# Two-layer attention, spatial-gating and gated-recurrence model with final norm

A Trainium2 kernel in raw Bass, and a series of changes to it. Each change is traced through the code, then its result is given.

The kernel runs `DEPTH` = 2 layers over 512 tokens as a stream of projection jobs, `JOBS`, which the compute engines walk in the same order. Weights are loaded raw, ACT copies them to a high part `WHI`, and Pool and DVE each subtract to form one half of the low part `WLO`, which lies on the same bytes as `RAW`; PE then multiplies in three terms. A prologue transposes x, scales it into `HH` and `HL`, sums its squares and builds the rotary tables. Within a layer ACT and DVE empty the PSUM banks and run the branch steps hung on `phase[n]`, and Pool does side subtractions. Counting semaphores order the engines, and Pool clears the per-layer ones and raises `layer_go` between layers.

## The inputs

The reference program's inputs, by name, type and shape:

~~~text
x: float32 [1, 512, 1024]
positions: int32 [1, 512]
w_in: float32 [2, 1024, 7936]
b_merge: float32 [2, 3, 1024]
w_branch: float32 [2, 3, 512, 1024]
w_out: float32 [2, 1024, 1024]
norm_g: float32 [2, 1024]
final_g: float32 [1024]
attn_sinks: float32 [2, 8]
sp_w: float32 [2, 8, 128, 128]
sp_b: float32 [2, 8, 128]
sp_ln_g: float32 [2, 512]
sp_ln_b: float32 [2, 512]
hgrn_lb: float32 [2, 512]
hgrn_norm_g: float32 [2, 512]
~~~

## The kernel

This version passes the check below. Parts that the changes do not touch are left out, as marked.

~~~python
from contextlib import ExitStack
import numpy as np
import concourse.bass as bass
from concourse import mybir
DEPTH, T, D = 2, 512, 1024
P = 128
KT = D // P
TB = T // P
A_HEADS, HD = 8, 64
EPS = 1e-6
ROPE_THETA = 10000.0
MASK_VALUE = -1e30
AQ, AK, AV, AG, BU, BV, BG, CQ, CF, CI, CG, MG = (
    int(v) for v in np.cumsum([0, 512, 128, 128, 512, 512, 512, 512, 512, 512, 512, 512]))
UC = 256
KB = 1024
UNITS = ([("q", 0), ("q", 1), ("k", 0), ("v", 0)]
         + [(k, p) for p in range(2) for k in ("cf", "cq", "ci")]
         + [("bv", 0), ("bv", 1), ("ag", 0), ("ag", 1), ("bu", 0), ("bu", 1)]
         + [("bg", 0), ("bg", 1), ("cg", 0), ("cg", 1)]
         + [(k, p * 3 + n) for p in range(4) for n in range(3) for k in ("merge", "mix")]
         + [("out", o) for o in range(4)])
NU = len(UNITS)
JOBS = [(u, t) for u in range(NU) for t in range(1 if UNITS[u][0] in ("k", "v") else 2)]
NJ = len(JOBS)
KIND = [UNITS[u][0] for u, _ in JOBS]
FIRST = {UNITS[u]: n for n, (u, t) in enumerate(JOBS) if t == 0}
JOBS_TO = [max(n for n, (v, _) in enumerate(JOBS) if v == u) + 1 for u in range(NU)]
BY_VECTOR = ("cf", "cq", "ag", "bu", "bg", "cg", "merge", "mix", "out")
EVAC_NO = []
for _k in KIND:
    _e = "v" if _k in BY_VECTOR else "a"
    EVAC_NO.append((_e, 1 + sum(e == _e for e, _ in EVAC_NO)))
SG_JOBS = [n for n in range(NJ) if KIND[n] in ("ag", "bu", "bg", "cg")]
GATE_JOBS = [n for n in SG_JOBS if KIND[n] != "bu"]
BRANCH = {"ag": 0, "bg": 1, "cg": 2}
LEVELS = 7
DIAG = (12, 24)
LATE = {0: 2, 1: 2, 3: 4, 4: 5}
ROPE_AT = (2, 3, 3, 4, 5)
E_POOL, E_VEC, E_OUT = (3, 7), (0, 1, 2, 4, 5, 6), (0, 1, 2, 3, 4, 5, 7, 6)
NJP = 3
WB, RB = 2, 3
assert NU % WB == 0 and NU % RB == 0
def constants():
    c = np.zeros((P, P + 16 * LEVELS + 8), np.float32)
    masks = c[:, P:P + 16 * LEVELS].view(np.uint8)
    c[:, 0:P] = np.eye(P)
    for lev in range(LEVELS):
        s = 64 >> lev
# ... lines 51 to 56 left out
    c[:, o] = np.tile(freq, P // (HD // 2))
    c[:, o + 1] = np.where(np.arange(P) % HD < HD // 2, -2.0, 2.0)
    return c
def build(nc, x, positions, w_in, b_merge, w_branch, w_out, norm_g, final_g, attn_sinks, sp_w, sp_b,
          sp_ln_g, sp_ln_b, hgrn_lb, hgrn_norm_g, consts, out):
    f32, f32r, i32 = mybir.dt.float32, mybir.dt.float32r, mybir.dt.int32
    ALU = mybir.AluOpType
    ACT = mybir.ActivationFunctionType
    AX = mybir.AxisListType.X
    SCALE = HD ** -0.5
    NC_ = consts.shape[1]
    ctx = ExitStack()
    with ctx:
        base = [-(-nc.sbuf_base // 32) * 32]
        def region(kib):
            at = base[0]
            base[0] += int(kib * KB)
            return at
        def at(name, shape, offset, dt=f32):
            return nc.alloc_sbuf_tensor_at(name, shape, dt, offset=offset)
        XT = at("xT", [P, KT, T], region(16))
        HH = at("h_hi", [P, KT, T], r_hh := region(16), f32r)
        HL = at("h_lo", [P, KT, T], region(16), f32r)
        r_raw = region(8 * RB)
        RAW = at("w_raw", [P, RB, KT * UC], r_raw)
        WLO = at("w_lo", [P, RB, KT * UC], r_raw, f32r)
        WHI = at("w_hi", [P, WB, KT * UC], region(8 * WB), f32r)
        r_brh, r_brl = region(24), region(24)
        BRH = at("branch_hi", [P, 3, 4, T], r_brh, f32r)
        BRL = at("branch_lo", [P, 3, 4, T], r_brl, f32r)
        OX = at("branch_out", [P, 3, 4, T], r_brh)
        r_ob, r_oc3 = r_brh + 8 * KB, r_brh + 22 * KB
        SPW = at("sp_w_rows", [P, 8, P], r_ob)
        LNG = at("ln_g", [P, T], r_ob + 4 * KB)
        LNB = at("ln_b", [P, T], r_ob + 6 * KB)
        SPB = at("sp_b_rows", [P, 4, P], r_oc3)
        PR = at("probs", [P, 2, TB, P], r_brl)
        VF = at("v_a_features", [P, T], r_brl)
        VA = at("v_a", [P, TB, P], r_brl + 4 * KB)
        KP = at("k_rot", [P, T], r_brl + 6 * KB)
        BC = [at(f"decay_cum{p}", [P, 2, T], r_brl + (8 + 8 * p) * KB) for p in range(2)]
        KK = [at(f"key_c{p}", [P, 2, T], r_brl + (12 + 8 * p) * KB) for p in range(2)]
        r_scr = region(40)
        YH = at("y_hi", [P, KT, T], r_scr, f32r)
        YL = at("y_lo", [P, KT, T], r_scr + 16 * KB, f32r)
        GM = at("merge_gate", [P, 2, 2, T], r_scr + 32 * KB)
        XTOK = at("x_tokens", [P, TB, D], r_scr)
        QP = at("q_rot", [P, 4, T], r_scr)
        GV = at("gelu_v", [P, TB, T], r_scr)
        PT = at("probsT", [P, 2, T], r_scr + 8 * KB)
        WT = at("sp_wT", [P, 8, P], r_scr + 8 * KB)
        QC = [at(f"query_c{p}", [P, 2, T], r_scr + (12 + 4 * p) * KB) for p in range(2)]
        VC = at("v_c", [P, TB, T], r_scr + 20 * KB)
        XL = [at(f"level_ops{b}", [P, 2 * T], r_scr + (28 + 4 * b) * KB) for b in range(2)]
        KHT = at("k_hatT", [P, 2, 3, P], r_scr + 36 * KB)
        VB = at("v_a_even", [P, TB, P], r_scr + 36 * KB)
        E = [at(f"decay{b}", [P, 2 * T], region(4)) for b in range(2)]
        SS = at("sum_sq", [P, T], base[0] - 2 * KB)
        QS = at("q_halves_swapped", [P, 3, T], base[0] - 8 * KB)
        r_at = region(4)
        AT = at("attnT", [P, 2, T], r_at)
        R1 = at("rope_cos", [P, T], r_at)
        R2 = at("rope_sin", [P, T], r_at + 2 * KB)
        TP = at("product", [P, 2, T], r_at)
        ST = at("state", [P, 2, 3, P], region(3))
        r_sg = region(4)
        SG = at("gate", [P, 2, T], r_sg)
        QR = at("q_raw", [P, 3, T], r_sg)
        TT = at("full", [P, 2, T], region(4))
        CST = at("consts", [P, NC_], region(NC_ * 4 / KB))
        ONE = at("ones", [P, P], region(0.5))
        RS = at("rstd", [P, T], region(2))
        COS = at("cos", [P, T], region(2))
        SIN = at("sin", [P, T], region(2))
# ... lines 131 to 134 left out
        VL = small[:, 0:96].rearrange("p (l c) -> p l c", l=2)
        VC48 = small[:, 96:144]
        SK, NSK = small[:, 152:160], small[:, 160:168]
        MX = small[:, 168:172]
        NM = small[:, 172:180].rearrange("p (b t) -> p b t", b=2)
        SM = small[:, 180:188].rearrange("p (b t) -> p b t", b=2)
        ES = small[:, 188:196].rearrange("p (b t) -> p b t", b=2)
        DN = small[:, 196:200]
        RD = small[:, 200:204]
        BS = small[:, 204:228].rearrange("p (b s) -> p b s", b=4)
        MV = small[:, 228:236].rearrange("p (b s) -> p b s", b=4)
        RL = small[:, 236:240]
        EP = small[:, 240:241]
        PIH = small[:, 241:242]
        RT = small[:, 242:246]
        VR = at("vec_rows", [96, P], r_brl)
        LBT = at("lb_work", [P, 64], r_brl + 1 * KB)
        POSI = at("pos_int", [P, T], r_brh, i32)
        ANG = at("angle", [P, T], r_brh + 2 * KB)
        TRN = at("turns", [P, T], r_brh + 4 * KB)
        SH = at("sin_half", [P, T], r_brh + 6 * KB)
        CH = at("cos_half", [P, T], r_brh + 8 * KB)
        OUT = at("out_tokens", [P, TB, D], r_hh)
        FGB = at("final_g_rows", [P, D], r_hh + 16 * KB)
        ID = CST[:, 0:P]
        FREQ, SIGN2 = (CST[:, P + 16 * LEVELS + c:P + 16 * LEVELS + c + 1] for c in (0, 1))
        def mask(lev):
            return CST[:, P + 16 * lev:P + 16 * (lev + 1)].bitcast(mybir.dt.uint8)
# ... lines 163 to 165 left out
        PJ = [ctx.enter_context(nc.psum_tensor(f"pj{b}", [P, T], f32)) for b in range(NJP)]
        M = [ctx.enter_context(nc.psum_tensor(f"mx{b}", [P, T], f32)) for b in range(5)]
        def sem(name):
            return ctx.enter_context(nc.semaphore(name))
        layer_sems = []
        def lsem(name):
            layer_sems.append(sem(name))
            return layer_sems[-1]
# ... lines 174 to 206 left out
        xg_hi, xg_lo = sem("xg_hi"), sem("xg_lo")
        first_hi, first_lo, first_lo_vec = sem("first_hi"), sem("first_lo"), sem("first_lo_vec")
        ss_ready = sem("ss_ready")
        x_in = [sem(f"x_in{j}") for j in range(KT // 2)]
        vec_in, cst_in, pos_in = sem("vec_in"), sem("cst_in"), sem("pos_in")
        fill_done, xT_done, xT_evac = sem("fill_done"), sem("xT_done"), sem("xT_evac")
        pro_step = sem("pro_step")
        p_half = sem("p_half")
        p_vec, p_act, p_sq, p_ss = sem("p_vec"), sem("p_act"), sem("p_sq"), sem("p_ss")
        vecT_done, p_diff, p_exp, p_trig, p_sin = sem("vecT_done"), sem("p_diff"), sem("p_exp"), sem("p_trig"), sem("p_sin")
        fg_in = sem("fg_in")
        e_sum, e_rstd, e_tr, e_scaled = (sem(n) for n in ("e_sum", "e_rstd", "e_tr", "e_scaled"))
        e_evac, e_evac_pool, out_sent = sem("e_evac"), sem("e_evac_pool"), sem("out_sent")
        def out_bank(n):
            return (M[0:4] + PJ + M[4:])[n]
        def bank_of(n):
            return M[n] if n < 2 else PJ[n % NJP]
        def evacuated(eng, n):
            which, value = EVAC_NO[n]
            eng.wait_ge(act_evac if which == "a" else vec_evac, value)
        def unit_loads(layer, u):
            kind, i = UNITS[u]
            def w(col, n):
                return w_in[layer, :, col:col + n].rearrange("(k p) c -> p k c", p=P)
# ... lines 231 to 250 left out
            return [(buf, w(c0 + i * UC, UC))]
        def part(buf, u, half):
            kind = UNITS[u][0]
            kn, cn = (4 if kind == "mix" else KT), (P if kind in ("k", "v") else UC)
            return buf.rearrange("p (k c) -> p k c", c=UC)[:, half * kn // 2:(half + 1) * kn // 2, 0:cn]
        LOADS = [4 if kind in ("q", "ag") else 2 if kind == "mix" and i % 3 == 0 else 1 for kind, i in UNITS]
        def loaded(u):
            return 16 * sum(LOADS[v] for v in range(RB, u + 1) if v % RB == u % RB)
        def load_weights(eng, layer, u):
            for dst, src in unit_loads(layer, u):
                eng.dma_start(dst, src).then_inc(first_in[u], 16)
        def x_bank(k):
            return (M[2:] + PJ)[k % 6]
        block = ctx.enter_context(nc.Block())
        @block.sync
        def _(sp):
            sp.dma_start(CST[:, :], consts[:, :]).then_inc(cst_in, 16)
            for j in range(KT // 2):
                c = slice(2 * j * P, 2 * (j + 1) * P)
                sp.dma_start(XTOK[:, :, c], x[0, :, c].rearrange("(b p) d -> p b d", p=P)).then_inc(x_in[j], 16)
                if j == 0:
                    load_weights(sp, 0, 0)
            for u in range(1, RB):
                load_weights(sp, 0, u)
            sp.wait_ge(p_trig, 1)
            with sp.Fori(0, DEPTH) as layer:
                sp.wait_ge(layer_go, layer + 1)
# ... lines 278 to 294 left out
            sp.wait_ge(xg_lo, (DEPTH + 1) * KT)
            sp.dma_start(FGB[:, :], final_g.partition_broadcast(P)).then_inc(fg_in, 16)
            for n in E_OUT:
                half, tb = divmod(n, TB)
# ... lines 299 to 306 left out
        def _(pe):
            pe.wait_ge(cst_in, 16)
            for k in range(KT):
                if k % 2 == 0:
                    pe.wait_ge(x_in[k // 2], 16)
                if k >= 6:
                    pe.wait_ge(xT_evac, k - 5)
                for tb in range(TB):
                    last = pe.transpose(x_bank(k)[:, tb * P:(tb + 1) * P], XTOK[:, tb, k * P:(k + 1) * P], ID)
                last.then_inc(xT_done, 1)
                if k == 1:
                    pe.wait_ge(vec_in, 16 * 4)
                    pe.transpose(M[0][:, 0:80], VR[0:80, :], CST[0:80, 0:80]).then_inc(vecT_done, 1)
            pe.wait_ge(fill_done, 1)
            def operands(n):
                u, t = JOBS[n]
                kind, i = UNITS[u]
                wh = WHI[:, u % WB, :].rearrange("p (k c) -> p k c", c=UC)
                wl = WLO[:, u % RB, :].rearrange("p (k c) -> p k c", c=UC)
                if kind == "mix":
                    return bank_of(n), wh, wl, BRH[:, i % 3], BRL[:, i % 3], 4
                if kind == "out":
                    return bank_of(n), wh, wl, YH, YL, KT
                return bank_of(n), wh, wl, HH, HL, KT
            def claim(n, layer):
                u, t = JOBS[n]
                if t == 0 and u < 2:
                    pe.wait_ge(first_lo, 2 * layer + u + 1)
                    pe.wait_ge(first_lo_vec, 2 * layer + u + 1)
                elif t == 0:
                    pe.wait_ge(w_lo, u - 1)
                    pe.wait_ge(w_lo_vec, u - 1)
                if n >= NJP + 2:
                    evacuated(pe, n - NJP)
            def three(bank, wh, wl, ah, al, first, final):
                pe.matmul(bank, wh, ah, start=first, stop=False)
                pe.matmul(bank, wh, al, start=False, stop=False)
                return pe.matmul(bank, wl, ah, start=False, stop=final)
            def project_both(n, layer):
                claim(n, layer)
                claim(n + 1, layer)
                for k in range(KT):
                    if n == 0:
                        pe.wait_ge(xg_lo, layer * KT + k + 1)
                        if k == KT - 1:
                            pe.wait_ge(layer_go, layer + 1)
                    else:
                        pe.wait_ge(y_lo, k + 1)
                    for t in range(2):
                        bank, wh, wl, ah, al, kn = operands(n + t)
                        c = slice(t * P, (t + 1) * P)
# ... lines 358 to 361 left out
            def project(n, layer):
                claim(n, layer)
                u, t = JOBS[n]
                kind, i = UNITS[u]
                bank, wh, wl, ah, al, kn = operands(n)
                if kind in ("ci", "bv"):
                    for b in range(2):
                        tok = slice((2 * t + b) * P, (2 * t + b + 1) * P)
                        for k in range(KT):
                            last = three(bank[:, b * UC:(b + 1) * UC], ah[:, k, tok], al[:, k, tok],
                                         wh[:, k, :], wl[:, k, :], k == 0, k == KT - 1)
                    last.then_inc(pj_done, 1)
                    return
                if kind == "mix" and i < 3 and t == 0:
                    pe.wait_ge(br_lo, 4 * (i + 1))
                c = slice(t * P, (t + 1) * P)
                for k in range(kn):
                    last = three(bank[:, :], wh[:, k, c], wl[:, k, c], ah[:, k, :], al[:, k, :],
                                 k == 0, k == kn - 1)
                last.then_inc(pj_done, 1)
            def transpose_values():
                evacuated(pe, FIRST[("v", 0)])
                for tb in range(TB):
                    last = pe.transpose(M[2][:, tb * P:(tb + 1) * P], VF[:, tb * P:(tb + 1) * P], ID)
                last.then_inc(vT_done, 1)
# ... lines 387 to 475 left out
            def head_norm(p):
                pe.wait_ge(oc_evac, p + 1)
                for hh in range(2):
                    last = pe.matmul(M[3 + hh][:, :], ONE[:, :], AT[:, hh, :], start=True, stop=True)
                last.then_inc(ocn_done, 1)
            def transpose_spatial():
                pe.wait_ge(side_in, 16 * 6)
                pe.wait_ge(pT_evac, A_HEADS)
                for g in range(8):
                    last = pe.transpose(M[g // 4][:, (g % 4) * P:(g % 4 + 1) * P], SPW[:, g, :], ID)
                last.then_inc(wT_done, 1)
# ... lines 487 to 517 left out
            with pe.Fori(0, DEPTH) as layer:
                for n in range(NJ):
                    if n in (0, FIRST[("out", 0)]):
                        project_both(n, layer)
                    elif n not in (1, FIRST[("out", 0)] + 1):
                        project(n, layer)
                    if n == 0:
                        pe.wait_ge(xT_evac, KT)
                        pe.wait_ge(ss_ready, layer + 1)
                        pe.matmul(M[4][:, :], ONE[:, :], SS[:, :], start=True, stop=True)
                        for tb in range(TB):
                            last = pe.matmul(M[3][:, tb:tb + 1], SS[:, tb * P:(tb + 1) * P], ONE[:, 0:1],
                                             start=True, stop=True)
                        last.then_inc(norm_sum, 1)
# ... lines 532 to 534 left out
            for n in range(2 * TB):
                half, tb = divmod(n, TB)
                if n == TB:
                    pe.wait_ge(ss_ready, DEPTH + 1)
                    for b in range(TB):
                        last = pe.matmul(M[4][:, b:b + 1], SS[:, b * P:(b + 1) * P], ONE[:, 0:1],
# ... lines 541 to 551 left out
        def _(act):
            steps = [0]
            def chained(ins):
                steps[0] += 1
                ins.then_inc(act_step, 1)
                act.wait_ge(act_step, steps[0])
# ... lines 558 to 562 left out
            def scaled_hi(k, layer):
                return act.activation(HH[:, k, :], XT[:, k, :], ACT.Copy, scale=VL[:, layer, k:k + 1])
            def split_first(u, value):
                act.wait_ge(first_in[u], value)
                for half in range(2):
                    act.activation(part(WHI[:, u, :], u, half), part(RAW[:, u, :], u, half), ACT.Copy)\
                       .then_inc(first_hi, 1)
            act.wait_ge(p_vec, 1)
            for k in range(KT):
                if k == 2:
                    split_first(0, 16 * LOADS[0])
                act.wait_ge(xT_done, k + 1)
                act.activation(XT[:, k, :], x_bank(k)[:, :], ACT.Copy).then_inc(xT_evac, 1)
                act.wait_ge(xT_evac, k + 1)
                scaled_hi(k, 0).then_inc(xg_hi, 1)
            split_first(1, 16 * LOADS[1])
            act.wait_ge(fill_done, 1)
            act.wait_ge(p_half, 1)
            act.activation(SH[:, :], ANG[:, :], ACT.Sin)
            act.activation(CH[:, :], TRN[:, :], ACT.Sin, bias=PIH, scale=-1.0).then_inc(p_sin, 1)
            act.wait_ge(p_diff, 1)
            act.activation(LBT[:, 12:20], LBT[:, 4:12], ACT.Exp).then_inc(p_exp, 1)
            def rsqrt(dst, src, scale):
                chained(act.activation(dst, src, ACT.Ln, bias=EP, scale=scale))
                return act.activation(dst, dst, ACT.Exp, scale=-0.5)
# ... lines 588 to 597 left out
            def evac(n):
                u, t = JOBS[n]
                kind, i = UNITS[u]
                src = bank_of(n)[:, :]
                done = act_evac
                if kind in BY_VECTOR:
                    return
                act.wait_ge(pj_done, n + 1)
                if kind in ("q", "k"):
                    if n >= 3:
                        act.wait_ge(rope_done, n - 2)
                    for a in range(0, P, HD):
                        b, c = a + HD // 2, a + HD
                        act.activation(QS[a:b, n % 3, :], src[b:c], ACT.Copy)
                        act.activation(QS[b:c, n % 3, :], src[a:b], ACT.Copy)
                    act.activation(QR[:, n % 3, :], src, ACT.Copy).then_inc(done, 1)
                elif kind == "v":
                    act.activation(VF[:, :], src, ACT.Copy).then_inc(done, 1)
                else:
                    if kind == "bv" and i == 0 and t == 0:
                        act.wait_ge(scores_done, A_HEADS)
                    dst, fn = (VC, ACT.Copy) if kind == "ci" else (GV, ACT.Gelu_apprx_tanh)
                    for b in range(2):
                        tb = 2 * t + b
                        last = act.activation(dst[:, tb, i * UC:(i + 1) * UC], src[:, b * UC:(b + 1) * UC], fn,
                                              scale=RT[:, tb:tb + 1])
                    last.then_inc(done, 1)
            def values():
                act.wait_ge(vT_done, 1)
                for b in range(TB):
                    last = act.activation(VA[:, b, :], M[2][:, b * P:(b + 1) * P], ACT.Copy, scale=RT[:, b:b + 1])
                last.then_inc(va_ready, 1)
            def gate(n):
                s = SG_JOBS.index(n)
                evacuated(act, n)
                fn = ACT.Gelu_apprx_tanh if KIND[n] == "bu" else ACT.Silu
                act.activation(SG[:, s % 2, :], SG[:, s % 2, :], fn).then_inc(sg_ready, 1)
# ... lines 635 to 654 left out
            def probsT_out(i):
                act.wait_ge(pT_done, i + 1)
                if i >= 2:
                    act.wait_ge(pv_done, i - 1)
                act.activation(PT[:, i % 2, :], M[1][:, :], ACT.Copy).then_inc(pT_evac, 1)
            def forget(p):
                act.wait_ge(clamped, p + 1)
# ... lines 662 to 668 left out
            def decay_exp(p, lev):
                act.wait_ge(diff_done, (LEVELS + 1) * p + lev + 1)
                act.activation(E[lev % 2][:, :], E[lev % 2][:, :], ACT.Exp).then_inc(decay_ready, 1)
            def block_exp(p):
                act.wait_ge(diff_done, (LEVELS + 1) * (p + 1))
                act.wait_ge(ops_ready, LEVELS * (p + 1))
                act.activation(E[1][:, 0:6 * P], E[1][:, 0:6 * P], ACT.Exp)
                act.activation(E[0][:, :], BC[p][:, :, :].rearrange("p h t -> p (h t)"), ACT.Exp)\
                   .then_inc(decay_ready, 1)
# ... lines 678 to 685 left out
            def recurrent_evac(p):
                act.wait_ge(oc_done, p + 1)
                for hh in range(2):
                    act.activation(OX[:, 2, 2 * p + hh, :], M[3 + hh][:, :], ACT.Copy)
                    last = act.activation(AT[:, hh, :], M[3 + hh][:, :], ACT.Square)
                last.then_inc(oc_evac, 1)
            def head_rstd(p):
                act.wait_ge(ocn_done, p + 1)
                for hh in range(2):
                    last = act.activation(AT[:, hh, :], M[3 + hh][:, :], ACT.Ln, bias=EP, scale=1.0 / P)
                chained(last)
                act.activation(AT[:, :, :], AT[:, :, :], ACT.Exp, scale=-0.5).then_inc(oc_rstd, 1)
# ... lines 698 to 704 left out
            def ln_rsqrt():
                act.wait_ge(ln_stats, 1)
                rsqrt(RL, MV[:, :, 1], 1.0).then_inc(ln_rstd, 1)
            def branch_hi(n):
                gi = GATE_JOBS.index(n)
                act.wait_ge(gated, SG_JOBS.index(n) + 1)
                kind = KIND[n]
                ct = n - FIRST[(kind, 0)]
                act.activation(BRH[:, BRANCH[kind], ct, :], TT[:, gi % 2, :], ACT.Copy).then_inc(br_hi, 1)
            def y_high(m):
                act.wait_ge(y_full, m + 1)
                act.activation(YH[:, m, :], TT[:, m % 2, :], ACT.Copy).then_inc(y_hi, 1)
            def next_x(m):
                evacuated(act, FIRST[("out", 0)] + m)
                if m >= 2:
                    act.wait_ge(ss_added, m - 1)
                act.activation(TP[:, m % 2, :], XT[:, m, :], ACT.Square).then_inc(sq_ready, 1)
                scaled_hi(m, DEPTH - 1).then_inc(xg_hi, 1)
            def token_rstd():
                act.wait_ge(norm_sum, 1)
                act.activation(RT, M[3][:, 0:TB], ACT.Ln, bias=EP, scale=1.0 / D)
                chained(act.activation(RS[:, :], M[4][:, :], ACT.Ln, bias=EP, scale=1.0 / D))
                act.activation(RT, RT, ACT.Exp, scale=-0.5)
                act.activation(RS[:, :], RS[:, :], ACT.Exp, scale=-0.5).then_inc(rstd_ready, 1)
                act.wait_ge(rstd_ready, 1)
            phase = {n: [] for n in range(NJ + 4)}
            phase[1].append((token_rstd,))
            phase[FIRST[("v", 0)] + 3].append((values,))
            for i in range(A_HEADS):
                phase[10 + i].append((probsT_out, i))
                phase[8 + i].append((softmax_exp, i))
            for p, d in enumerate(DIAG):
                phase[FIRST[("cf", p)] + 2].append((forget, p))
                for lev in range(LEVELS):
# ... lines 739 to 783 left out
        def _(pool):
            pool.memset(ONE[:, :], 1.0)
            pool.memset(EP, EPS)
            pool.memset(PIH, float(np.pi / 2)).then_inc(fill_done, 1)
            pool.sem_inc(layer_go, 1)
            def sub(dst, full, hi):
                return pool.tensor_tensor(out=dst, in0=full, in1=hi.bitcast(f32), op=ALU.subtract)
            def split_lo(u):
                pool.wait_ge(w_hi, 2 * (u - 1) - 1)
                sub(part(WLO[:, u % RB, :], u, 0), part(RAW[:, u % RB, :], u, 0), part(WHI[:, u % WB, :], u, 0))\
                    .then_inc(w_lo, 1)
            def split_first(u, value):
                pool.wait_ge(first_hi, value)
                sub(part(WLO[:, u, :], u, 0), part(RAW[:, u, :], u, 0), part(WHI[:, u, :], u, 0))\
                    .then_inc(first_lo, 1)
            split_first(0, 1)
            for k in range(KT):
                pool.wait_ge(xT_evac, k + 1)
                if k >= 2:
                    pool.wait_ge(p_ss, k - 1)
                pool.tensor_tensor(out=TP[:, k % 2, :], in0=XT[:, k, :], in1=XT[:, k, :], op=ALU.mult)\
                    .then_inc(p_sq, 1)
            split_first(1, 3)
            def ln_affine():
                pool.wait_ge(side_in, 16 * 6)
                pool.wait_ge(ln_scaled, 1)
                pool.tensor_tensor(out=GV[:, :, :], in0=GV[:, :, :], op=ALU.mult,
                                   in1=LNG[:, :].unsqueeze(1).to_broadcast([P, TB, T])).then_inc(pool_step, 1)
                pool.wait_ge(pool_step, 1)
                pool.tensor_tensor(out=GV[:, :, :], in0=GV[:, :, :], op=ALU.add,
                                   in1=LNB[:, :].unsqueeze(1).to_broadcast([P, TB, T])).then_inc(gv_ready, 1)
            def branch_lo(n):
                gi = GATE_JOBS.index(n)
                pool.wait_ge(br_hi, gi + 1)
                kind = KIND[n]
                ct = n - FIRST[(kind, 0)]
                if kind == "bg" and ct == 0:
                    pool.wait_ge(oc_done, 1)
                if kind == "cg" and ct == 0:
                    pool.wait_ge(oc_done, 2)
                sub(BRL[:, BRANCH[kind], ct, :], TT[:, gi % 2, :], BRH[:, BRANCH[kind], ct, :]).then_inc(br_lo, 1)
            def y_low(m):
                pool.wait_ge(y_hi, m + 1)
                sub(YL[:, m, :], TT[:, m % 2, :], YH[:, m, :]).then_inc(y_lo, 1)
            phase = {n: [] for n in range(NJ + 4)}
            phase[23].append((ln_affine,))
# ... lines 830 to 833 left out
            with pool.Fori(0, DEPTH) as layer:
                for n in range(NJ + 4):
                    if n < NJ and n > 0 and JOBS[n][1] == 0 and JOBS[n][0] + 1 < NU:
                        split_lo(JOBS[n][0] + 1)
                    for f, *a in phase[n]:
                        f(*a)
                split_first(0, 4 * layer + 5)
                split_first(1, 4 * layer + 7)
                pool.drain()
                pool.wait_ge(layer_done, 4)
                pool.sem_clear(range(first_num, last_num + 1))
                pool.sem_inc(layer_go, 1)
            pool.wait_ge(fg_in, 16)
            for i, n in enumerate(E_POOL):
                half, tb = divmod(n, TB)
                c = slice(half * T, (half + 1) * T)
                pool.wait_ge(e_scaled, i + 1)
                pool.tensor_tensor(out=OUT[:, tb, c], in0=OUT[:, tb, c], in1=FGB[:, c], op=ALU.mult)\
                    .then_inc(e_evac_pool, 1)
        @block.vector
        def _(dve):
            steps = [0]
            def chained(ins):
                steps[0] += 1
                ins.then_inc(vec_step, 1)
                dve.wait_ge(vec_step, steps[0])
            psteps = [0]
            def pchain(ins):
                psteps[0] += 1
                ins.then_inc(pro_step, 1)
                dve.wait_ge(pro_step, psteps[0])
# ... lines 865 to 868 left out
            last.then_inc(p_vec, 1)
            pchain(dve.tensor_copy(LBT[:, 24:32], M[0][:, 72:80]))
            dve.wait_ge(p_vec, 1)
            L0, L1, mx = LBT[:, 24:28], LBT[:, 28:32], LBT[:, 0:4]
            pchain(dve.tensor_tensor(out=mx, in0=L0, in1=L1, op=ALU.max))
            dve.tensor_tensor(out=LBT[:, 4:8], in0=L0, in1=mx, op=ALU.subtract)
            dve.tensor_tensor(out=LBT[:, 8:12], in0=L1, in1=mx, op=ALU.subtract).then_inc(p_diff, 1)
            def angles():
                dve.wait_ge(pos_in, 16)
                dve.wait_ge(cst_in, 16)
                pchain(dve.tensor_copy(ANG[:, :], POSI[:, :]))
                pchain(dve.tensor_scalar(ANG[:, :], ANG[:, :], FREQ, None, ALU.mult))
                magic = 1.5 * 2.0 ** 23
                two_pi = 2.0 * np.pi
                c1 = 6.28125
                c2 = float(np.float32(np.round((two_pi - c1) * 2.0 ** 21) / 2.0 ** 21))
                c3 = float(np.float32(two_pi - c1 - c2))
                pchain(dve.tensor_scalar(TRN[:, :], ANG[:, :], float(1.0 / two_pi), magic, ALU.mult, ALU.add))
                pchain(dve.tensor_scalar(TRN[:, :], TRN[:, :], -magic, None, ALU.add))
                for c in (c1, c2, c3):
                    pchain(dve.scalar_tensor_tensor(out=ANG[:, :], in0=TRN[:, :], scalar=-c, in1=ANG[:, :],
                                                    op0=ALU.mult, op1=ALU.add))
                pchain(dve.tensor_scalar(ANG[:, :], ANG[:, :], 0.5, None, ALU.mult))
                dve.scalar_tensor_tensor(out=TRN[:, :], in0=ANG[:, :], scalar=-1.0, in1=ANG[:, :],
                                         op0=ALU.mult, op1=ALU.max).then_inc(p_half, 1)
            def scaled_lo(k, layer, value):
                dve.wait_ge(xg_hi, value)
                return dve.scalar_tensor_tensor(out=HL[:, k, :], in0=XT[:, k, :], scalar=VL[:, layer, k:k + 1],
                                                in1=HH[:, k, :].bitcast(f32), op0=ALU.mult, op1=ALU.subtract)
            def split_first(u, value):
                dve.wait_ge(first_hi, value)
                dve.tensor_tensor(out=part(WLO[:, u, :], u, 1), in0=part(RAW[:, u, :], u, 1),
                                  in1=part(WHI[:, u, :], u, 1).bitcast(f32), op=ALU.subtract).then_inc(first_lo_vec, 1)
            def square_added(k):
                dve.wait_ge(p_sq, k + 1)
                if k == 0:
                    dve.tensor_copy(SS[:, :], TP[:, 0, :]).then_inc(p_ss, 1)
                    return
                dve.wait_ge(p_ss, k)
                add = dve.tensor_tensor(out=SS[:, :], in0=SS[:, :], in1=TP[:, k % 2, :], op=ALU.add)
                add.then_inc(ss_ready if k == KT - 1 else p_ss, 1)
            for k in range(KT):
                if k == 2:
                    angles()
                    split_first(0, 2)
                scaled_lo(k, 0, k + 1).then_inc(xg_lo, 1)
                if k >= 2:
                    square_added(k - 2)
            square_added(KT - 2)
            square_added(KT - 1)
            split_first(1, 4)
            dve.wait_ge(p_exp, 1)
            e0, e1, sm, p0, p1 = (LBT[:, c:c + 4] for c in (12, 16, 32, 36, 40))
            pchain(dve.tensor_tensor(out=sm, in0=e0, in1=e1, op=ALU.add))
            pchain(dve.reciprocal(sm, sm))
            pchain(dve.tensor_tensor(out=p0, in0=e0, in1=sm, op=ALU.mult))
            pchain(dve.tensor_tensor(out=p1, in0=e1, in1=sm, op=ALU.mult))
            pchain(dve.tensor_tensor(out=p1, in0=p0, in1=p1, op=ALU.add))
            pchain(dve.tensor_tensor(out=VL[:, 0, 36:40], in0=p0, in1=p0, op=ALU.subtract))
            pchain(dve.tensor_tensor(out=VL[:, 1, 36:40], in0=p1, in1=p0, op=ALU.subtract))
            pchain(dve.tensor_scalar(VL[:, :, 36:40], VL[:, :, 36:40], 0.0, 1.0, ALU.max, ALU.min))
            pchain(dve.tensor_scalar(VL[:, :, 40:44], VL[:, :, 36:40], -1.0, 1.0, ALU.mult, ALU.add))
            pchain(dve.tensor_scalar(VL[:, :, 44:48], VL[:, :, 40:44], -1.0, None, ALU.mult))
# ... lines 932 to 934 left out
            pchain(dve.tensor_tensor(out=COS[:, :], in0=SH[:, :], in1=SH[:, :], op=ALU.mult))
            dve.tensor_scalar(COS[:, :], COS[:, :], -2.0, 1.0, ALU.mult, ALU.add).then_inc(p_trig, 1)
            dve.wait_ge(p_trig, 1)
            def evac(n):
                u, t = JOBS[n]
                kind, i = UNITS[u]
                if kind not in BY_VECTOR:
                    return
                src = bank_of(n)[:, :]
                dve.wait_ge(pj_done, n + 1)
                if kind in ("cf", "cq"):
                    dst = (BC if kind == "cf" else QC)[i]
                    dve.tensor_tensor(out=dst[:, t, :], in0=src, in1=RS[:, :], op=ALU.mult).then_inc(vec_evac, 1)
                elif n in SG_JOBS:
                    s = SG_JOBS.index(n)
                    if s >= 2:
                        dve.wait_ge(gated, s - 1)
                    else:
                        dve.wait_ge(rope_done, 5)
                    dve.tensor_tensor(out=SG[:, s % 2, :], in0=src, in1=RS[:, :], op=ALU.mult).then_inc(vec_evac, 1)
                elif kind == "merge":
                    if i >= 2:
                        evacuated(dve, FIRST[("mix", i - 2)] + t)
                    dve.tensor_tensor(out=GM[:, i % 2, t, :], in0=src, in1=RS[:, :], op=ALU.mult)\
                       .then_inc(vec_evac, 1)
                elif kind == "mix":
                    p, b = divmod(i, 3)
                    dve.wait_ge(gm_ready, 2 * i + t + 1)
                    if b == 0:
                        if p == 0:
                            dve.wait_ge(br_lo, 12)
                            dve.wait_ge(oc_ready, 2)
                        else:
                            dve.wait_ge(y_lo, 2 * p)
                        dve.tensor_tensor(out=TT[:, t, :], in0=src, in1=GM[:, i % 2, t, :], op=ALU.mult)\
                           .then_inc(vec_evac, 1)
                        return
                    dve.tensor_tensor(out=TP[:, t, :], in0=src, in1=GM[:, i % 2, t, :], op=ALU.mult)\
                       .then_inc(vec_evac, 1)
                    evacuated(dve, n)
                    add = dve.tensor_tensor(out=TT[:, t, :], in0=TT[:, t, :], in1=TP[:, t, :], op=ALU.add)
                    if b == 2:
                        add.then_inc(y_full, 1)
                    else:
                        chained(add)
                else:
                    m = 2 * i + t
                    dve.tensor_tensor(out=XT[:, m, :], in0=src, in1=XT[:, m, :], op=ALU.add).then_inc(vec_evac, 1)
            def split_lo(u):
                dve.wait_ge(w_hi, 2 * (u - 1))
                dve.tensor_tensor(out=part(WLO[:, u % RB, :], u, 1), in0=part(RAW[:, u % RB, :], u, 1),
                                  in1=part(WHI[:, u % WB, :], u, 1).bitcast(f32), op=ALU.subtract).then_inc(w_lo_vec, 1)
            def rope(r):
                evacuated(dve, r)
# ... lines 989 to 997 left out
            def values_even():
                dve.wait_ge(va_ready, 1)
                dve.tensor_copy(VB[0:64, :, :], VA[0:64, :, :])
                dve.tensor_copy(VB[64:128, 1:TB, :], VA[64:128, 0:TB - 1, :]).then_inc(vb_ready, 1)
            def clamp(p):
                evacuated(dve, FIRST[("cf", p)] + 1)
                dve.tensor_scalar(BC[p][:, :, :], BC[p][:, :, :], -44.0, None, ALU.max).then_inc(clamped, 1)
            def neg_max(i):
                head = i // 2 + 4 * (i % 2)
# ... lines 1007 to 1023 left out
            def attn_out(j):
                dve.wait_ge(pv_done, 2 * j + 2)
                dve.tensor_copy(OX[:, 0, j, :], M[2][:, :]).then_inc(oa_evac, 1)
# ... lines 1027 to 1038 left out
            def halves(a, s):
                return a.rearrange("p (b u s) -> p b u s", u=2, s=s)
            def diffs(p, lev):
# ... lines 1042 to 1051 left out
                dve.tensor_tensor(out=e[:, :, 0, :], in0=mid, in1=b[:, :, 0, :], op=ALU.subtract)
                dve.tensor_tensor(out=e[:, :, 1, :], in0=b[:, :, 1, :], in1=mid, op=ALU.subtract).then_inc(diff_done, 1)
            def operands(p, lev):
                s = 64 >> lev
# ... lines 1056 to 1131 left out
            def spatial_mask():
                dve.wait_ge(wT_evac, 1)
                dve.memset(WT[64:128, :, 0:64], 0.0).then_inc(wT_ready, 1)
# ... lines 1135 to 1174 left out
            def next_x(m, layer):
                dve.wait_ge(sq_ready, m + 1)
                if m == 0:
                    dve.wait_ge(state_ready, 2)
                    dve.tensor_copy(SS[:, :], TP[:, 0, :]).then_inc(ss_added, 1)
                else:
                    dve.wait_ge(ss_added, m)
                    add = dve.tensor_tensor(out=SS[:, :], in0=SS[:, :], in1=TP[:, m % 2, :], op=ALU.add)
                    add.then_inc(ss_ready if m == KT - 1 else ss_added, 1)
                scaled_lo(m, DEPTH - 1, (layer + 1) * KT + m + 1).then_inc(xg_lo, 1)
            def sinks():
                dve.wait_ge(side_in, 16 * 6)
                chained(dve.tensor_scalar(NSK, SK, -1.0, None, ALU.mult))
            phase = {n: [] for n in range(NJ + 4)}
            for r, n in enumerate(ROPE_AT):
                phase[n].append((rope, r))
            phase[6].append((sinks,))
            phase[FIRST[("v", 0)] + 4].append((values_even,))
            for i in range(A_HEADS):
                phase[8 + i].append((neg_max, i))
            for p, d in enumerate(DIAG):
                phase[FIRST[("cf", p)] + 2].append((clamp, p))
                phase[FIRST[("cf", p)] + 3].append((keys_and_sums, p))
# ... lines 1198 to 1219 left out
            with dve.Fori(0, DEPTH) as layer:
# ... lines 1221 to 1225 left out
                for n in range(NJ + 4):
# ... lines 1227 to 1229 left out
                        split_lo(JOBS[n][0] + 1)
                    for f, *a in phase[n]:
                        f(*[layer if v == "layer" else v for v in a])
                    if split and not early:
                        split_lo(JOBS[n][0] + 1)
                    if n == JOBS_TO[NU - 2] + 1:
                        split_first(0, 4 * layer + 6)
                    if n < NJ:
                        evac(n)
                split_first(1, 4 * layer + 8)
                dve.drain().then_inc(layer_done, 1)
            dve.wait_ge(p_act, 1)
            dve.reciprocal(RT, RT).then_inc(e_rstd, 1)
            dve.wait_ge(e_rstd, 1)
            dve.wait_ge(fg_in, 16)
            for n in E_VEC:
                half, tb = divmod(n, TB)
# ... lines 1247 to 1250 left out
_INS = ["x", "positions", "w_in", "b_merge", "w_branch", "w_out", "norm_g", "final_g", "attn_sinks", "sp_w",
        "sp_b", "sp_ln_g", "sp_ln_b", "hgrn_lb", "hgrn_norm_g"]
def kernel(**inputs):
# ... lines 1254 to 1260 left out
    args = {n[3:]: nc.dram_tensor(n, a.shape, _mybir.dt.from_np(a.dtype), kind="ExternalInput").ap()
            for n, a in arrays.items()}
    o = nc.dram_tensor("out_0", (1, T, D), _mybir.dt.float32, kind="ExternalOutput").ap()
# ... lines 1264 to 1266 left out
~~~

## The check

Each version is built for the chip and then run in the instruction-level simulator with its race detector on. The run must end, and the outputs must be finite and agree with the reference within bounds. A version can fail by a data race (a PSUM bank conflict among them), a semaphore race, a deadlock, NaN or inf, wrong values, a read of memory that it has not written, or a refusal by the build. The simulator fills memory that was never written with NaN and refuses most reads of bytes that still belong to an earlier tile.

## Change 1, to the kernel above

~~~diff
--- before.py
+++ after.py
@@ -268,7 +268,7 @@
             for j in range(KT // 2):
                 c = slice(2 * j * P, 2 * (j + 1) * P)
                 sp.dma_start(XTOK[:, :, c], x[0, :, c].rearrange("(b p) d -> p b d", p=P)).then_inc(x_in[j], 16)
-                if j == 0:
+                if j == 1:
                     load_weights(sp, 0, 0)
             for u in range(1, RB):
                 load_weights(sp, 0, u)
@@ -331,7 +331,8 @@
             def claim(n, layer):
                 u, t = JOBS[n]
                 if t == 0 and u < 2:
-                    pe.wait_ge(first_lo, 2 * layer + u + 1)
+                    if u == 1:
+                        pe.wait_ge(first_lo, 2 * layer + 2)
                     pe.wait_ge(first_lo_vec, 2 * layer + u + 1)
                 elif t == 0:
                     pe.wait_ge(w_lo, u - 1)
~~~

The load of unit 0's weights is issued after the second pair of x columns instead of the first, and `claim` waits on `first_lo` only for unit 1. Two things are to be checked: whether ACT's `split_first(0, ...)` at `k == 2` gets `first_in[0]` without a cycle of waits, and whether every matmul that reads half 0 of unit 0's `WLO` is ordered after Pool's write of it.

SP's prologue loop issues x pairs 0 and 1, then unit 0's weights, then the remaining pairs, and the loop holds no wait. `LOADS[0]` is 4, so DMA completions alone bring `first_in[0]` to 64, the value ACT asks for at `k == 2`. No engine's progress is needed for it, so this place closes no circle.

Half 0 of unit 0 holds k = 0 to 3. Pool writes it in `split_first(0, 1)` after `first_hi` 1 and signals `first_lo`. PE reads it from the first matmuls of `project_both(0, layer)` on. For unit 0 `claim` now waits only on `first_lo_vec`, at 1 in layer 0. DVE raises that for half 1, in its `k == 2` step, after `first_hi` 2.

The other wait ahead of k = 0 is `xg_lo` 1, also from DVE. DVE's first wait on `p_sq`, the signal of Pool's squares, is in `square_added(0)`, after that `split_first`. `fill_done` covers only Pool's memsets. PE's read of `WLO` half 0 is therefore unordered against Pool's subtraction, and early bytes there are raw weights.

Verdict: it fails with a data race.

Result: the version failed with a data race.

~~~text
RaceCondition: Single-core race (core 0)
READ(w_lo_53) without proper synchronization with prior op WRITE(w_lo_53) which is Pool instruction #9, but this READ is only synchronized with Pool instructions through #7.
Prior Instruction I-4185 :  PL TensorTensor wait:S[first_hi]>=1 out=[dt.float32r@w_lo_53_set:[[6144, 128], [1, 1024]]] in=[dt.float32@w_raw_52_set:[[6144, 128], [1, 1024]], dt.float32@w_hi_54_set:[[4096, 128], [1, 1024]]] op=AluOpType.subtract  update:S[first_lo]++1
Current Instruction I-582 :  PE Matmult out=[dt.float32@mx0_set:[[512, 128], [1, 512]]] in=[dt.float32r@h_hi_50_set:[[4096, 128], [1, 512]], dt.float32r@w_lo_53_set:[[6144, 128], [1, 128]]] start_tensor_calc=False stop_tensor_calc=False tile_size=(128, 128) tile_position=(0, 0) 
~~~

## Change 2, to the kernel above

This one passes the check and is taken as given; some later changes start from it.

~~~diff
--- before.py
+++ after.py
@@ -35,7 +35,7 @@
 GATE_JOBS = [n for n in SG_JOBS if KIND[n] != "bu"]
 BRANCH = {"ag": 0, "bg": 1, "cg": 2}
 LEVELS = 7
-DIAG = (12, 24)
+DIAG = (12, 25)
 LATE = {0: 2, 1: 2, 3: 4, 4: 5}
 ROPE_AT = (2, 3, 3, 4, 5)
 E_POOL, E_VEC, E_OUT = (3, 7), (0, 1, 2, 4, 5, 6), (0, 1, 2, 3, 4, 5, 7, 6)
@@ -268,7 +268,7 @@
             for j in range(KT // 2):
                 c = slice(2 * j * P, 2 * (j + 1) * P)
                 sp.dma_start(XTOK[:, :, c], x[0, :, c].rearrange("(b p) d -> p b d", p=P)).then_inc(x_in[j], 16)
-                if j == 0:
+                if j == 1:
                     load_weights(sp, 0, 0)
             for u in range(1, RB):
                 load_weights(sp, 0, u)
@@ -331,7 +331,8 @@
             def claim(n, layer):
                 u, t = JOBS[n]
                 if t == 0 and u < 2:
-                    pe.wait_ge(first_lo, 2 * layer + u + 1)
+                    if u == 1:
+                        pe.wait_ge(first_lo, 2 * layer + 2)
                     pe.wait_ge(first_lo_vec, 2 * layer + u + 1)
                 elif t == 0:
                     pe.wait_ge(w_lo, u - 1)
@@ -348,6 +349,8 @@
                 for k in range(KT):
                     if n == 0:
                         pe.wait_ge(xg_lo, layer * KT + k + 1)
+                        if k == KT // 2:
+                            pe.wait_ge(first_lo, 2 * layer + 1)
                         if k == KT - 1:
                             pe.wait_ge(layer_go, layer + 1)
                     else:
@@ -569,7 +572,7 @@
                        .then_inc(first_hi, 1)
             act.wait_ge(p_vec, 1)
             for k in range(KT):
-                if k == 2:
+                if k == 4:
                     split_first(0, 16 * LOADS[0])
                 act.wait_ge(xT_done, k + 1)
                 act.activation(XT[:, k, :], x_bank(k)[:, :], ACT.Copy).then_inc(xT_evac, 1)
@@ -794,16 +797,16 @@
                     .then_inc(w_lo, 1)
             def split_first(u, value):
                 pool.wait_ge(first_hi, value)
-                sub(part(WLO[:, u, :], u, 0), part(RAW[:, u, :], u, 0), part(WHI[:, u, :], u, 0))\
+                sub(part(WLO[:, u, :], u, 1), part(RAW[:, u, :], u, 1), part(WHI[:, u, :], u, 1))\
                     .then_inc(first_lo, 1)
-            split_first(0, 1)
+            split_first(0, 2)
             for k in range(KT):
                 pool.wait_ge(xT_evac, k + 1)
                 if k >= 2:
                     pool.wait_ge(p_ss, k - 1)
                 pool.tensor_tensor(out=TP[:, k % 2, :], in0=XT[:, k, :], in1=XT[:, k, :], op=ALU.mult)\
                     .then_inc(p_sq, 1)
-            split_first(1, 3)
+            split_first(1, 4)
             def ln_affine():
                 pool.wait_ge(side_in, 16 * 6)
                 pool.wait_ge(ln_scaled, 1)
@@ -837,8 +840,8 @@
                         split_lo(JOBS[n][0] + 1)
                     for f, *a in phase[n]:
                         f(*a)
-                split_first(0, 4 * layer + 5)
-                split_first(1, 4 * layer + 7)
+                split_first(0, 4 * layer + 6)
+                split_first(1, 4 * layer + 8)
                 pool.drain()
                 pool.wait_ge(layer_done, 4)
                 pool.sem_clear(range(first_num, last_num + 1))
@@ -873,18 +876,19 @@
             pchain(dve.tensor_tensor(out=mx, in0=L0, in1=L1, op=ALU.max))
             dve.tensor_tensor(out=LBT[:, 4:8], in0=L0, in1=mx, op=ALU.subtract)
             dve.tensor_tensor(out=LBT[:, 8:12], in0=L1, in1=mx, op=ALU.subtract).then_inc(p_diff, 1)
+            two_pi = 2.0 * np.pi
             def angles():
                 dve.wait_ge(pos_in, 16)
                 dve.wait_ge(cst_in, 16)
                 pchain(dve.tensor_copy(ANG[:, :], POSI[:, :]))
                 pchain(dve.tensor_scalar(ANG[:, :], ANG[:, :], FREQ, None, ALU.mult))
                 magic = 1.5 * 2.0 ** 23
-                two_pi = 2.0 * np.pi
+                pchain(dve.tensor_scalar(TRN[:, :], ANG[:, :], float(1.0 / two_pi), magic, ALU.mult, ALU.add))
+                pchain(dve.tensor_scalar(TRN[:, :], TRN[:, :], -magic, None, ALU.add))
+            def reduced_angles():
                 c1 = 6.28125
                 c2 = float(np.float32(np.round((two_pi - c1) * 2.0 ** 21) / 2.0 ** 21))
                 c3 = float(np.float32(two_pi - c1 - c2))
-                pchain(dve.tensor_scalar(TRN[:, :], ANG[:, :], float(1.0 / two_pi), magic, ALU.mult, ALU.add))
-                pchain(dve.tensor_scalar(TRN[:, :], TRN[:, :], -magic, None, ALU.add))
                 for c in (c1, c2, c3):
                     pchain(dve.scalar_tensor_tensor(out=ANG[:, :], in0=TRN[:, :], scalar=-c, in1=ANG[:, :],
                                                     op0=ALU.mult, op1=ALU.add))
@@ -897,8 +901,8 @@
                                                 in1=HH[:, k, :].bitcast(f32), op0=ALU.mult, op1=ALU.subtract)
             def split_first(u, value):
                 dve.wait_ge(first_hi, value)
-                dve.tensor_tensor(out=part(WLO[:, u, :], u, 1), in0=part(RAW[:, u, :], u, 1),
-                                  in1=part(WHI[:, u, :], u, 1).bitcast(f32), op=ALU.subtract).then_inc(first_lo_vec, 1)
+                dve.tensor_tensor(out=part(WLO[:, u, :], u, 0), in0=part(RAW[:, u, :], u, 0),
+                                  in1=part(WHI[:, u, :], u, 0).bitcast(f32), op=ALU.subtract).then_inc(first_lo_vec, 1)
             def square_added(k):
                 dve.wait_ge(p_sq, k + 1)
                 if k == 0:
@@ -910,13 +914,16 @@
             for k in range(KT):
                 if k == 2:
                     angles()
-                    split_first(0, 2)
+                if k == 4:
+                    split_first(0, 1)
                 scaled_lo(k, 0, k + 1).then_inc(xg_lo, 1)
+                if k == 7:
+                    reduced_angles()
                 if k >= 2:
                     square_added(k - 2)
             square_added(KT - 2)
             square_added(KT - 1)
-            split_first(1, 4)
+            split_first(1, 3)
             dve.wait_ge(p_exp, 1)
             e0, e1, sm, p0, p1 = (LBT[:, c:c + 4] for c in (12, 16, 32, 36, 40))
             pchain(dve.tensor_tensor(out=sm, in0=e0, in1=e1, op=ALU.add))
@@ -1233,10 +1240,10 @@
                     if split and not early:
                         split_lo(JOBS[n][0] + 1)
                     if n == JOBS_TO[NU - 2] + 1:
-                        split_first(0, 4 * layer + 6)
+                        split_first(0, 4 * layer + 5)
                     if n < NJ:
                         evac(n)
-                split_first(1, 4 * layer + 8)
+                split_first(1, 4 * layer + 7)
                 dve.drain().then_inc(layer_done, 1)
             dve.wait_ge(p_act, 1)
             dve.reciprocal(RT, RT).then_inc(e_rstd, 1)
~~~

## Change 3, to the kernel above

This one passes the check and is taken as given; a later change starts from it.

~~~diff
--- before.py
+++ after.py
@@ -36,8 +36,7 @@
 BRANCH = {"ag": 0, "bg": 1, "cg": 2}
 LEVELS = 7
 DIAG = (12, 24)
-LATE = {0: 2, 1: 2, 3: 4, 4: 5}
-ROPE_AT = (2, 3, 3, 4, 5)
+LATE = {0: 2, 1: 2, 3: 4}
 E_POOL, E_VEC, E_OUT = (3, 7), (0, 1, 2, 4, 5, 6), (0, 1, 2, 3, 4, 5, 7, 6)
 NJP = 3
 WB, RB = 2, 3
@@ -214,7 +213,7 @@
         p_half = sem("p_half")
         p_vec, p_act, p_sq, p_ss = sem("p_vec"), sem("p_act"), sem("p_sq"), sem("p_ss")
         vecT_done, p_diff, p_exp, p_trig, p_sin = sem("vecT_done"), sem("p_diff"), sem("p_exp"), sem("p_trig"), sem("p_sin")
-        fg_in = sem("fg_in")
+        xT_evac_vec, fg_in = sem("xT_evac_vec"), sem("fg_in")
         e_sum, e_rstd, e_tr, e_scaled = (sem(n) for n in ("e_sum", "e_rstd", "e_tr", "e_scaled"))
         e_evac, e_evac_pool, out_sent = sem("e_evac"), sem("e_evac_pool"), sem("out_sent")
         def out_bank(n):
@@ -310,7 +309,7 @@
                 if k % 2 == 0:
                     pe.wait_ge(x_in[k // 2], 16)
                 if k >= 6:
-                    pe.wait_ge(xT_evac, k - 5)
+                    pe.wait_ge((xT_evac, xT_evac_vec)[k % 2], 1)
                 for tb in range(TB):
                     last = pe.transpose(x_bank(k)[:, tb * P:(tb + 1) * P], XTOK[:, tb, k * P:(k + 1) * P], ID)
                 last.then_inc(xT_done, 1)
@@ -522,7 +521,9 @@
                     elif n not in (1, FIRST[("out", 0)] + 1):
                         project(n, layer)
                     if n == 0:
-                        pe.wait_ge(xT_evac, KT)
+                        pe.wait_ge(xT_evac, 4)
+                        pe.wait_ge(xT_evac_vec, 4)
+                    if n == 2:
                         pe.wait_ge(ss_ready, layer + 1)
                         pe.matmul(M[4][:, :], ONE[:, :], SS[:, :], start=True, stop=True)
                         for tb in range(TB):
@@ -571,11 +572,18 @@
             for k in range(KT):
                 if k == 2:
                     split_first(0, 16 * LOADS[0])
-                act.wait_ge(xT_done, k + 1)
-                act.activation(XT[:, k, :], x_bank(k)[:, :], ACT.Copy).then_inc(xT_evac, 1)
-                act.wait_ge(xT_evac, k + 1)
+                if k % 2 == 0:
+                    act.wait_ge(xT_done, k + 1)
+                    act.activation(XT[:, k, :], x_bank(k)[:, :], ACT.Copy).then_inc(xT_evac, 1)
+                    act.wait_ge(xT_evac, k // 2 + 1)
+                else:
+                    act.wait_ge(xT_evac_vec, k // 2 + 1)
                 scaled_hi(k, 0).then_inc(xg_hi, 1)
             split_first(1, 16 * LOADS[1])
+            for k in range(KT):
+                if k >= 2:
+                    act.wait_ge(p_ss, k - 1)
+                act.activation(TP[:, k % 2, :], XT[:, k, :], ACT.Square).then_inc(p_sq, 1)
             act.wait_ge(fill_done, 1)
             act.wait_ge(p_half, 1)
             act.activation(SH[:, :], ANG[:, :], ACT.Sin)
@@ -728,7 +736,7 @@
                 act.activation(RS[:, :], RS[:, :], ACT.Exp, scale=-0.5).then_inc(rstd_ready, 1)
                 act.wait_ge(rstd_ready, 1)
             phase = {n: [] for n in range(NJ + 4)}
-            phase[1].append((token_rstd,))
+            phase[3].append((token_rstd,))
             phase[FIRST[("v", 0)] + 3].append((values,))
             for i in range(A_HEADS):
                 phase[10 + i].append((probsT_out, i))
@@ -797,12 +805,6 @@
                 sub(part(WLO[:, u, :], u, 0), part(RAW[:, u, :], u, 0), part(WHI[:, u, :], u, 0))\
                     .then_inc(first_lo, 1)
             split_first(0, 1)
-            for k in range(KT):
-                pool.wait_ge(xT_evac, k + 1)
-                if k >= 2:
-                    pool.wait_ge(p_ss, k - 1)
-                pool.tensor_tensor(out=TP[:, k % 2, :], in0=XT[:, k, :], in1=XT[:, k, :], op=ALU.mult)\
-                    .then_inc(p_sq, 1)
             split_first(1, 3)
             def ln_affine():
                 pool.wait_ge(side_in, 16 * 6)
@@ -899,24 +901,25 @@
                 dve.wait_ge(first_hi, value)
                 dve.tensor_tensor(out=part(WLO[:, u, :], u, 1), in0=part(RAW[:, u, :], u, 1),
                                   in1=part(WHI[:, u, :], u, 1).bitcast(f32), op=ALU.subtract).then_inc(first_lo_vec, 1)
-            def square_added(k):
-                dve.wait_ge(p_sq, k + 1)
-                if k == 0:
-                    dve.tensor_copy(SS[:, :], TP[:, 0, :]).then_inc(p_ss, 1)
-                    return
-                dve.wait_ge(p_ss, k)
-                add = dve.tensor_tensor(out=SS[:, :], in0=SS[:, :], in1=TP[:, k % 2, :], op=ALU.add)
-                add.then_inc(ss_ready if k == KT - 1 else p_ss, 1)
             for k in range(KT):
                 if k == 2:
                     angles()
                     split_first(0, 2)
+                if k % 2 == 0:
+                    dve.wait_ge(xT_done, k + 2)
+                    dve.tensor_copy(XT[:, k + 1, :], x_bank(k + 1)[:, :]).then_inc(xT_evac_vec, 1)
+                else:
+                    dve.wait_ge(xT_evac_vec, k // 2 + 1)
                 scaled_lo(k, 0, k + 1).then_inc(xg_lo, 1)
-                if k >= 2:
-                    square_added(k - 2)
-            square_added(KT - 2)
-            square_added(KT - 1)
             split_first(1, 4)
+            for k in range(KT):
+                dve.wait_ge(p_sq, k + 1)
+                if k == 0:
+                    dve.tensor_copy(SS[:, :], TP[:, 0, :]).then_inc(p_ss, 1)
+                else:
+                    dve.wait_ge(p_ss, k)
+                    add = dve.tensor_tensor(out=SS[:, :], in0=SS[:, :], in1=TP[:, k % 2, :], op=ALU.add)
+                    add.then_inc(ss_ready if k == KT - 1 else p_ss, 1)
             dve.wait_ge(p_exp, 1)
             e0, e1, sm, p0, p1 = (LBT[:, c:c + 4] for c in (12, 16, 32, 36, 40))
             pchain(dve.tensor_tensor(out=sm, in0=e0, in1=e1, op=ALU.add))
@@ -1186,7 +1189,7 @@
                 dve.wait_ge(side_in, 16 * 6)
                 chained(dve.tensor_scalar(NSK, SK, -1.0, None, ALU.mult))
             phase = {n: [] for n in range(NJ + 4)}
-            for r, n in enumerate(ROPE_AT):
+            for r, n in enumerate((3, 4, 4, 5, 6)):
                 phase[n].append((rope, r))
             phase[6].append((sinks,))
             phase[FIRST[("v", 0)] + 4].append((values_even,))
~~~

## Change 4, on top of change 2

~~~diff
--- before.py
+++ after.py
@@ -268,7 +268,7 @@
             for j in range(KT // 2):
                 c = slice(2 * j * P, 2 * (j + 1) * P)
                 sp.dma_start(XTOK[:, :, c], x[0, :, c].rearrange("(b p) d -> p b d", p=P)).then_inc(x_in[j], 16)
-                if j == 1:
+                if j == 2:
                     load_weights(sp, 0, 0)
             for u in range(1, RB):
                 load_weights(sp, 0, u)
@@ -923,7 +923,7 @@
                     square_added(k - 2)
             square_added(KT - 2)
             square_added(KT - 1)
-            split_first(1, 3)
+            split_first(1, 4)
             dve.wait_ge(p_exp, 1)
             e0, e1, sm, p0, p1 = (LBT[:, c:c + 4] for c in (12, 16, 32, 36, 40))
             pchain(dve.tensor_tensor(out=sm, in0=e0, in1=e1, op=ALU.add))
@@ -1240,10 +1240,10 @@
                     if split and not early:
                         split_lo(JOBS[n][0] + 1)
                     if n == JOBS_TO[NU - 2] + 1:
-                        split_first(0, 4 * layer + 5)
+                        split_first(0, 4 * layer + 6)
                     if n < NJ:
                         evac(n)
-                split_first(1, 4 * layer + 7)
+                split_first(1, 4 * layer + 8)
                 dve.drain().then_inc(layer_done, 1)
             dve.wait_ge(p_act, 1)
             dve.reciprocal(RT, RT).then_inc(e_rstd, 1)
~~~

Unit 0's weight load is issued one x pair later, and three of DVE's `split_first` calls wait for a `first_hi` value one higher. Two things are to be checked: whether ACT can raise `first_hi` to each new value without needing DVE to pass that wait, and whether the later load reaches `first_in[0]` without blocking the transposes that ACT's `k == 4` step follows.

ACT's `split_first` has one wait, on `first_in[u]`, and then issues both halves, each with `.then_inc(first_hi, 1)`. Nothing stands between the two activations, so the even count follows the odd one on ACT's queue: 4 after 3, `4 * layer + 6` after `4 * layer + 5`, and `4 * layer + 8` after `4 * layer + 7`. DVE does nothing that the second half waits for. Pool asks for the same even counts in its own calls. DVE still reads and writes half 0, which the odd count had already made ready, so the higher value only delays it.

SP issues x pairs 0, 1 and 2, the four loads of unit 0, then pair 3, without a wait in that loop. ACT's steps k = 0 to 3 need `xT_done` 4, for which PE uses `x_in[0]` and `x_in[1]`. At `k == 4` ACT waits for `first_in[0]` 64, which DMAs alone supply. PE's transposes 4 and 5 wait only for x, and 6 and 7 ask for `xT_evac` 1 and 2, raised by ACT before its `k == 4` step. Both places hold.

Verdict: it passes the check.

Result: the version passed the check.

## Change 5, on top of change 2

~~~diff
--- before.py
+++ after.py
@@ -797,9 +797,9 @@
                     .then_inc(w_lo, 1)
             def split_first(u, value):
                 pool.wait_ge(first_hi, value)
-                sub(part(WLO[:, u, :], u, 1), part(RAW[:, u, :], u, 1), part(WHI[:, u, :], u, 1))\
+                sub(part(WLO[:, u, :], u, 0), part(RAW[:, u, :], u, 0), part(WHI[:, u, :], u, 0))\
                     .then_inc(first_lo, 1)
-            split_first(0, 2)
+            split_first(0, 1)
             for k in range(KT):
                 pool.wait_ge(xT_evac, k + 1)
                 if k >= 2:
~~~

Pool's `split_first` now works on half 0 of `WLO`, and its prologue call for unit 0 waits for `first_hi` of 1. Two things are to be checked: whether Pool and DVE together turn both halves of units 0 and 1 into low parts, and whether no two engines access the same half of `WLO` and `RAW` without a wait between them.

In the version it starts from, DVE's `split_first` reads `part(RAW[:, u, :], u, 0)` and writes half 0 of `WLO`. Pool's `split_first` now names half 0 as well. Neither function subtracts half 1 of units 0 and 1, so PE's k = 4 to 7 would multiply raw words as the low part. That is a fault, but PE's `claim(0, layer)` waits on `first_lo_vec`, which only DVE's half 0 subtraction raises, so something earlier decides.

`RAW` and `WLO` are both placed at `r_raw` with one shape, so half 0 of each is the same bytes. Pool waits for `first_hi` 1, reads `RAW` and overwrites those bytes as `WLO`; its squares, which raise `p_sq`, come behind in its FIFO queue. DVE waits for `p_sq` 1 and 2 in `square_added(0)` and `square_added(1)`, at k = 2 and 3, before its `split_first(0, 1)` at `k == 4`. Its subtraction then reads `RAW` bytes that belong to `WLO`, which is refused. A chip would subtract `WHI` twice.

Verdict: it reads memory that it has not written, or goes out of bounds.

Result: the version read memory that it had not written, or went out of bounds.

~~~text
RuntimeError: Attempt to read data for sbuf tensor w_raw_52 (id: 9) accessed memory that's potentially conflicting with
  - w_lo_53 (line 76, 
~~~

## Change 6, on top of change 2

~~~diff
--- before.py
+++ after.py
@@ -268,7 +268,7 @@
             for j in range(KT // 2):
                 c = slice(2 * j * P, 2 * (j + 1) * P)
                 sp.dma_start(XTOK[:, :, c], x[0, :, c].rearrange("(b p) d -> p b d", p=P)).then_inc(x_in[j], 16)
-                if j == 1:
+                if j == 0:
                     load_weights(sp, 0, 0)
             for u in range(1, RB):
                 load_weights(sp, 0, u)
@@ -331,8 +331,7 @@
             def claim(n, layer):
                 u, t = JOBS[n]
                 if t == 0 and u < 2:
-                    if u == 1:
-                        pe.wait_ge(first_lo, 2 * layer + 2)
+                    pe.wait_ge(first_lo, 2 * layer + u + 1)
                     pe.wait_ge(first_lo_vec, 2 * layer + u + 1)
                 elif t == 0:
                     pe.wait_ge(w_lo, u - 1)
~~~

Unit 0's weight load returns to the place after the first x pair, and `claim` again waits on `first_lo` for both first units. Two things are to be checked: whether Pool can raise `first_lo` to `2 * layer + 1` without any work that PE does after `claim`, and whether the remaining wait at `k == KT // 2` agrees with that count in both layers.

Pool's prologue `split_first(0, 2)` waits for `first_hi` 2. ACT raises that at `k == 4`, after `xT_done` 4 from PE's prologue transposes and `first_in[0]` 64 from loads that SP issues without a wait. All of that precedes PE's `claim(0, 0)`, so `first_lo` 1 needs nothing behind it.

In layer 1 the claim asks for 3, raised by Pool's `split_first(0, 4 * layer + 6)` in layer 0. By then PE has passed `y_lo` 8 in the out-projection's `project_both` and `w_lo` NU - 2 in its last unit's claim, so Pool's `y_low` and `split_lo` steps are done. Pool's count 6 follows 5 on ACT with no wait between, and 5 is what DVE needs for `first_lo_vec` 3, which the same claim awaits.

The wait at `k == KT // 2` asks for `2 * layer + 1`, the same number as the claim: 1, then 3. Pool raises `first_lo` to 1 and 2 in the prologue and 3 and 4 in layer 0. Half 1, Pool's half, is therefore ready before any of unit 0's matmuls, and half 0 stays behind `first_lo_vec`.

Verdict: it passes the check.

Result: the version passed the check.

## Change 7, to the kernel above

~~~diff
--- before.py
+++ after.py
@@ -348,6 +348,8 @@
                 for k in range(KT):
                     if n == 0:
                         pe.wait_ge(xg_lo, layer * KT + k + 1)
+                        if k == KT // 2:
+                            pe.wait_ge(first_lo, 2 * layer + 1)
                         if k == KT - 1:
                             pe.wait_ge(layer_go, layer + 1)
                     else:
@@ -569,7 +571,7 @@
                        .then_inc(first_hi, 1)
             act.wait_ge(p_vec, 1)
             for k in range(KT):
-                if k == 2:
+                if k == 4:
                     split_first(0, 16 * LOADS[0])
                 act.wait_ge(xT_done, k + 1)
                 act.activation(XT[:, k, :], x_bank(k)[:, :], ACT.Copy).then_inc(xT_evac, 1)
~~~

ACT's `split_first(0, ...)` moves from `k == 2` to `k == 4`, and PE gains a wait on `first_lo` at `k == KT // 2`. Two things are to be checked: whether ACT can reach `k == 4` while DVE stands at `split_first(0, 2)` in its own `k == 2` step, and whether the added wait asks for a count of `first_lo` that is reached in each layer.

ACT's prologue loop waits on `xT_done` and on its own `xT_evac`; `p_vec` stands before the loop and comes from DVE before DVE's loop. PE raises `xT_done` to 4 with `cst_in`, `x_in[0]`, `x_in[1]` and `vec_in`, and its first wait on `xT_evac` is at k = 6. ACT therefore reaches `k == 4` while DVE stands at `split_first(0, 2)`. There it needs `first_in[0]` 64, supplied by four DMAs, and raises `first_hi` to 1 and 2. Pool's wait for 1 and DVE's for 2 both pass. Pool's squares 0 and 1 need no `p_ss`, so `square_added(0)` gets its `p_sq` 1, and the later pairs follow.

Pool raises `first_lo` to 1 and 2 in the prologue and to 3 and 4 in layer 0. `claim(0, layer)` waits for `2 * layer + 1` ahead of the k loop. The added line asks for that number again, 1 in layer 0 and 3 in layer 1, so it has been reached when PE arrives. All reads of `WLO` stay behind `claim`.

Verdict: it passes the check.

Result: the version passed the check.

## Change 8, on top of change 3

~~~diff
--- before.py
+++ after.py
@@ -736,7 +736,7 @@
                 act.activation(RS[:, :], RS[:, :], ACT.Exp, scale=-0.5).then_inc(rstd_ready, 1)
                 act.wait_ge(rstd_ready, 1)
             phase = {n: [] for n in range(NJ + 4)}
-            phase[3].append((token_rstd,))
+            phase[1].append((token_rstd,))
             phase[FIRST[("v", 0)] + 3].append((values,))
             for i in range(A_HEADS):
                 phase[10 + i].append((probsT_out, i))
~~~

ACT's `token_rstd` moves from `phase[3]` to `phase[1]`, while PE still issues the norm sums after job 2. Two things are to be checked: whether PE can reach `norm_sum` without any ACT step that comes after `token_rstd` in ACT's order, and whether `RT`, `RS` and the `act_step` counts keep the order that their readers and waits need.

PE raises `norm_sum` after `project(2, layer)`. The waits that `claim` gives jobs 0, 1 and 2 are `first_lo` and `first_lo_vec`, up to `2 * layer + 2`; its `evacuated` wait begins at n = `NJP + 2` = 5. The k loop of `project_both` adds `xg_lo` and `layer_go`, and then come `xT_evac` 4, `xT_evac_vec` 4 and `ss_ready`. In layer 0 these come from the prologue, where ACT's own part ends before its layer loop. In layer 1 `xg_lo` and `ss_ready` come from the `next_x` steps of layer 0, `first_lo` and `first_lo_vec` from its `split_first` calls, and `layer_go` from Pool at its end. ACT's evacuations of jobs 0 to 2 are not among them, so ACT may stand in `token_rstd` while PE goes on.

`token_rstd` writes `RT` and `RS` behind `norm_sum`, and PE passed `layer_go` before raising it, so layer 0's readers are finished. ACT's readers of `RT`, `values` at phase 8 and the `ci` and `bv` evacuations from job 10, stay behind phase 1, and `rstd_ready` is raised earlier in ACT's order. `chained` numbers its calls as they are issued, so `act_step` counts still match their waits.

Verdict: it passes the check.

Result: the version passed the check.
